# A change to a kernel

A Trainium2 kernel in raw Bass. Each change is traced through the code before it is run; then its result is given, and at the end why.

## The inputs

From the reference program:

~~~python
D_MODEL = 1024
BATCH = 1
SEQ = 1024
DEPTH = 1
DEC_BATCH = 8
DEC_SEQ = 4
PAST_LEN = 256
PAGE_SIZE = 128
HEAD_DIM = 64
W_FOX = D_MODEL // 4
W_NSA = D_MODEL // 4
W_HG = D_MODEL // 2
H_FOX = W_FOX // HEAD_DIM
H_NSA = W_NSA // HEAD_DIM
DK_HG = 128
DV_HG = 128
H_HG = W_HG // DV_HG
N_NSA_BRANCH_KV = 6
P_IN = 3 * W_FOX + H_FOX + W_NSA + N_NSA_BRANCH_KV * HEAD_DIM + 3 * H_NSA + 2 * H_HG * DK_HG + 2 * W_HG
Q_BLOCK = 128
FOX_FGATE_BIAS = 4.0
CMP_LEN = 32
CMP_STRIDE = 16
CMP_HIDDEN = 128
SLC_LEN = 64
SLC_TOPN = 16
N_LOCAL_FORCED = 2
WINDOW = 512
N_BUCKETS = 32
MAX_DIST = 128
HG_CHUNK = 64
N_EXPERTS = 16
N_GROUPS = 4
E_PER_GROUP = N_EXPERTS // N_GROUPS
TOPK = 2
D_EXPERT = 256
ALPHA = (2 * DEPTH) ** 0.25
BETA = (8 * DEPTH) ** -0.25
EPS = 1e-5
NEG = -1e30
BIG = 1e30
TINY = 1e-30
F32 = jnp.float32
kernel_name = 'hybrid_fox_nsa_hgrn2_grouped_moe_step'
~~~

The reference program's inputs, by name, type and shape:

~~~text
x_prompt: float32 [1, 1024, 1024]
x_sample: float32 [8, 4, 1024]
cache_fox_kv: float32 [1, 20, 128, 2, 4, 64]
cache_fox_logf: float32 [1, 20, 128, 4]
cache_nsa_kv: float32 [1, 20, 128, 4, 64]
state_nsa_win: float32 [1, 8, 256, 2, 64]
state_hgrn: float32 [1, 8, 4, 128, 128]
page_table: int32 [8, 2]
ln_in_g: float32 [1024]
ln_in_b: float32 [1024]
w_in: float32 [1, 1024, 3472]
b_in: float32 [1, 3472]
hg_lb_logits: float32 [1, 512]
hg_norm_g: float32 [1, 128]
nsa_cmp_w1: float32 [1, 2, 32, 64, 128]
nsa_cmp_w2: float32 [1, 2, 128, 64]
nsa_cmp_pe: float32 [1, 2, 32, 64]
rel_bias_table: float32 [32, 4]
w_out: float32 [1, 1024, 1024]
ln1_g: float32 [1, 1024]
ln1_b: float32 [1, 1024]
router_w: float32 [1024, 16]
router_bias: float32 [16]
exp_w1: float32 [1, 16, 1024, 256]
exp_w3: float32 [1, 16, 1024, 256]
exp_w2: float32 [1, 16, 256, 1024]
ln2_g: float32 [1, 1024]
ln2_b: float32 [1, 1024]
~~~

## The kernel

This version passes the check below. Parts that the changes do not touch are left out, as marked.

~~~python
import math
from contextlib import ExitStack
import numpy as np
import concourse.bass as bass
from concourse import mybir
F32 = mybir.dt.float32
I32 = mybir.dt.int32
ALU = mybir.AluOpType
ACT = mybir.ActivationFunctionType
AXX = mybir.AxisListType.X
P = 128
D = 1024
NC = D // P
SEQ = 1024
DB, DS = 8, 4
NS = DB * DS
NTOK = SEQ + NS
NT = 9
# ... lines 19 to 23 left out
HR = 64
HALVES = NE + (2 * NTOK - NE) // HR
SEG = HALVES // 4
TILES = HALVES // 2
SLOTS = HALVES * HR
NLIM = -(-NTOK // HR)
assert HALVES == 4 * SEG
ALPHA = 2 ** 0.25
EPS = 1e-5
# ... lines 33 to 41 left out
SLCW, WINW = 1151, 767
STRIPW = SLCW + WINW
HALF_GELU = NCMP + DB * NCMPS
# ... lines 45 to 50 stand in the diff
    return P if t < 8 else NS
def bucket(n):
    return n if n < 16 else min(31, 16 + int(np.float32(math.log(n / 16)) / math.log(8) * 16 + 1e-6))
CONST = {}
def shape_constants():
    parts, at = [], 0
    def put(name, a):
        nonlocal at
        full = np.zeros((P, a.shape[1]), np.float32)
# ... lines 60 to 71 left out
    q_of, bk = i // 32, i % 32
# ... lines 73 to 94 left out
    put("iota", np.tile(np.arange(P) * 1.0, (P, 1)))
    tokens = np.arange(NT)[None, :] * P + i[:, None]
    put("token_id", np.tile(np.where(tokens < NTOK, tokens, 0), (1, 2)))
# ... lines 98 to 118 left out
        self.nc, self.ctx, self.known = nc, ctx, known
        self.sems, self.count, self.at = {}, {}, {}
# ... lines 121 to 131 left out
class Engine:
    def __init__(self, ev, e, name):
        self.ev, self.e, self.name, self.jobs = ev, e, name, {}
    def stage(self, name):
        self.key = f"{name}_by_{self.name}"
    def at(self, event):
        key, n = self.ev.known[event] if self.ev.known else ("counting", 1)
        return self.ev.sem(key), n
    def own(self):
        return self.ev.sem(self.last), self.ev.count[self.last]
    def done(self, *events):
        self.last = self.key
        return self.ev.add(self.key, 1, events)
    def moved(self, key, event=None):
        return self.ev.add(key, 16, [event or key])
    def free(self, ring):
        n, depth = self.jobs.get(ring, -1) + 1, len(self.banks[ring])
        return self.at(("drained", ring, n - depth) if n >= depth else "ident_in")
    def emptied(self, ring):
        return self.at(("drained", ring, self.jobs[ring]))
    def bank(self, ring):
        n = self.jobs[ring] = self.jobs.get(ring, -1) + 1
        return self.banks[ring][n % len(self.banks[ring])]
    def filled(self, ring, *events):
        return self.done(("filled", ring, self.jobs[ring]), *events)
    def full(self, ring):
        return self.at(("filled", ring, self.jobs.get(ring, -1) + 1))
    def job(self, ring):
        return self.bank(ring)
    def drained(self, ring, *events):
        return self.done(("drained", ring, self.jobs[ring]), *events)
# ... lines 163 to 166 left out
def program(nc, ctx, I, O_, known):
    ev = Events(nc, ctx, known)
    arena = ctx.enter_context(nc.sbuf_tensor("arena", [P, 53200], F32))
    banks = {r: [ctx.enter_context(nc.psum_tensor(f"{r}{n}", [P, 512], F32))[:, :] for n in range(4)] for r in ("vec", "act")}
# ... lines 171 to 174 left out
    class Zone:
        def __init__(self, at):
            self.at = at
        def take(self, n, *shape, dt=F32):
            a = arena[:, self.at:self.at + n]
            self.at += n
            assert self.at <= 53200, self.at
            if dt is not F32:
                a = a.bitcast(dt)
            if len(shape) == 1:
                a = a.rearrange("p (a b) -> p a b", a=shape[0])
            if len(shape) == 2:
                a = a.rearrange("p (a b c) -> p a b c", a=shape[0], b=shape[1])
            return a
    def skew(base, offset, *dims):
        return bass.AP(base.tensor, base.offset + offset, [list(base.ap[0])] + [list(d) for d in dims])
    z = Zone(0)
    consts = z.take(CW)
# ... lines 193 to 199 stand in the diff
    fkv8, nkvg8 = z.take(512), z.take(400)
    GI = z.take(8 * 16, 8)
    pt_sb, tabX = z.take(16, dt=I32), z.take(H)
# ... lines 203 to 205 left out
    z = Zone(top)
# ... lines 207 to 260 left out
    X = z.take(NT * D, NT)
# ... lines 262 to 267 left out
    Ss = [zs.take(SK) for _ in range(4)]
    PTs = [zs.take(3 * (P + 16), 3) for _ in range(4)]
    fox_sums, sparse_sums = zs.take(512), zs.take(P)
    sg, sm, ss, gsel = zs.take(12), zs.take(8), zs.take(8), zs.take(4)
    assert zs.at <= attention_end, (zs.at, attention_end)
    x1T = z.take(NC * NTOK, NC)
# ... lines 274 to 280 stand in the diff
    rs, csum = zr.take(NT * NE, NT), zr.take(10 * NE, 10)
    KK = zk.take(DB * PAST, DB, NP)
    rb, rm, r1, r2, slot = (zr.take(NT * NE, NT) for _ in range(5))
# ... lines 284 to 287 left out
    c12, s12 = zr.take(2 * NT, 2), zr.take(2 * NT, 2)
    s_int, ek_int, change_int = zr.take(2 * NT, 2, dt=I32), zr.take(HALVES, dt=I32), zr.take(HALVES, dt=I32)
    row_of, tile_of, row_token = zr.take(2 * NT), zr.take(2 * NT), zr.take(TILES, dt=I32)
    row_int, tile_int = zr.take(2 * NT, dt=I32), zr.take(2 * NT, dt=I32)
    zi, zx = Zone(z.at), Zone(z.at)
    in_row, in_tile = zi.take(2 * NT * HR, 2 * NT), zi.take(2 * NT * HALVES, 2 * NT)
    rcmp = zi.take(HALVES * NE, HALVES)
# ... lines 295 to 301 stand in the diff
    ysb = [zy.take(D, 2) for _ in range(2)]
    w_blocks = [[(0, HQ + h * P, P), (P, HF + h * P, P), (2 * P, HG + h * P, P), (3 * P, HI + h * P, P)] for h in range(H)]
    w_blocks.append([x for h in range(H) for x in ((h * P, FQ + h * HD, HD), (h * P + HD, NQ + h * HD, HD))])
    w_blocks.append([(0, FK, 512)])
    w_blocks.append([(0, NKV, 396), (396, FF, 4)])
# ... lines 307 to 312 left out
    PAIRS = [(h, i, kinds) for h in range(H) for i in range(8) for kinds in (("fox", "slc"), ("win", "cmp"))]
    def unit_keys(kind, i):
        if kind == "cmp":
            return 0, min(8 * i + 7, NCMP), 1
        first = max(0, i - 4) if kind == "win" else 0
# ... lines 318 to 326 left out
    def bias_pieces(h, i, kind, a, n):
        first, L, _ = unit_keys(kind, i)
# ... lines 329 to 334 left out
        if kind == "win":
            blocks = local_blocks(i)[a > 0]
            return [(0, n, skew(strip_w[h % 2], WIN - P * i + blocks[0] * P, [2 * P, len(blocks)], [1, P]))]
# ... lines 338 to 340 left out
    def score_tiles(d):
        return Sw[d // 2 % 2] if d % 2 else S[d // 2 % 2]
    def turned_tiles(d):
# ... lines 344 to 349 stand in the diff
    x1_rows = nc.dram_tensor("x1_rows", (NTOK, D), F32, kind="Internal").ap()
    y_rows = nc.dram_tensor("y_rows", (SLOTS, D), F32, kind="Internal").ap()
    block = ctx.enter_context(nc.Block())
    def bcast(src, n):
        return bass.AP(src.tensor, src.offset, [[0, P], [1, n]])
    def after(k, n):
        return not isinstance(k, int) or k >= n
# ... lines 357 to 366 left out
    def _(e):
        E = Engine(ev, e, "sync")
        xp, xs = I["x_prompt"][0], I["x_sample"].rearrange("b t d -> (b t) d")
        for t in range(NT):
            e.dma_start(X1[:rows(t), t, :], xp[t * P:(t + 1) * P] if t < 8 else xs).then_inc(*E.moved(f"x{t}_in"))
            if t == 2:
                e.dma_start(ident, I["consts"][:, 0:P]).then_inc(*E.moved("ident_in"))
# ... lines 374 to 379 left out
        def load_w(k):
# ... lines 381 to 383 left out
            for a, c, n in ([w_blocks[0][x] for x in (1, 0, 2, 3)] if k == 0 else w_blocks[k]):
                e.dma_start(dst[:, :, a:a + n], w_view[:, :, c:c + n]).then_inc(*(E.moved(f"w{k % 2}_in", ("w_in", k)) if k else E.moved(f"first{a // P}_in", ("w_in", 0, a // P))))
        load_w(0)
        e.dma_start(consts[:, P:], I["consts"][:, P:]).then_inc(*E.moved("consts_in"))
        e.dma_start(ln_g, bcast(I["ln_in_g"], D)).then_inc(*E.moved("ln_in"))
        e.dma_start(ln_b, bcast(I["ln_in_b"], D)).then_inc(*E.moved("ln_in"))
# ... lines 390 to 399 left out
        e.wait_ge(*E.at("strip rows"))
        e.dma_start(strip_row, strip_tmp[0:H, :]).then_inc(*E.moved("strips_out", "strips stored"))
        load_w(1)
        e.wait_ge(*E.at("x_spill"))
        e.wait_ge(*E.at("strips stored"))
        for h in range(H):
            e.dma_start(strip_rows[h], bcast(strip_row[h], STRIPW)).then_inc(*E.moved("strips_spread", "strips spread"))
# ... lines 407 to 450 left out
        def load_wo(half, chunks):
            cols, name = slice(half * 512, half * 512 + 512), f"wo{half}_in"
            if chunks.start < 4:
                e.dma_start(Wo[half][0:64, chunks, :], wo_rows[0][:, chunks, cols]).then_inc(*E.moved(name))
                e.dma_start(Wo[half][64:128, chunks, :], wo_rows[1][:, chunks, cols]).then_inc(*E.moved(name))
            else:
                e.dma_start(Wo[half][:, chunks, :], wo_rows[2][:, chunks.start - 4:chunks.stop - 4, cols]).then_inc(*E.moved(name))
# ... lines 458 to 461 left out
        e.dma_start(ln_g, bcast(I["ln1_g"][0], D)).then_inc(*E.moved("ln1_in"))
        e.dma_start(ln_b, bcast(I["ln1_b"][0], D)).then_inc(*E.moved("ln1_in"))
# ... lines 464 to 474 left out
        def load_residual(t):
            e.dma_start(X[:rows(t), t, :], x_spill[:rows(t), t * D:(t + 1) * D]).then_inc(*E.moved(f"xres{t}_in"))
        load_residual(0)
        load_residual(1)
        for n in range(DB * NP):
            e.dma_start(skew(FoxK[:, n // NP, n % NP, :], 0, [DB * NP * 256, 2], [1, 256]), kvp[page_of(n)].rearrange("a p k x -> p (a k) x")).then_inc(*E.moved("fox_cache_in"))
# ... lines 481 to 490 left out
        e.wait_ge(*E.at("x1 normalised"))
        e.dma_start(ln_g, bcast(I["ln2_g"][0], D)).then_inc(*E.moved("ln2_in"))
        e.dma_start(ln_b, bcast(I["ln2_b"][0], D)).then_inc(*E.moved("ln2_in"))
        e.wait_ge(*E.at("experts known"))
# ... lines 495 to 502 left out
        e.wait_ge(*E.at("changes known"))
        def next_gate_up(j, p):
            first, second = ((stream, expert_at(stream, j), fresh_at(stream, j)) for stream in (p, 2 + p))
# ... lines 506 to 508 left out
        def next_down(j, p):
            first, second = ((stream, expert_at(stream, j), fresh_at(stream, j)) for stream in (p, 2 + p))
            e.wait_ge(msem["dn_filled"], 4 * j + 2 * p - 2)
            for stream, expert, fresh in (first, second):
# ... lines 513 to 516 left out
        with e.Fori(2, SEG) as j:
            next_gate_up(j, 0)
            next_down(j - 1, 1)
# ... lines 520 to 529 stand in the diff
        E = Engine(ev, e, "tensor")
        E.banks = banks
        mm = e.matmul
        E.stage("p1")
# ... lines 534 to 586 left out
        for n, piece in enumerate(pieces_of(0)):
            if n < 3:
                e.wait_ge(*E.at(("xT ready", n)))
# ... lines 590 to 744 left out
        def scores(d):
            h, i, kinds = PAIRS[d]
            for j, a, n in score_chunks(i, kinds):
                kind = kinds[j]
                first, L, nb = unit_keys(kind, i)
# ... lines 750 to 760 left out
        def transposes(d):
            h, i, kinds = PAIRS[d]
            e.wait_ge(*E.at(("probs", d)))
            for j, kind in enumerate(kinds):
                _, L, nb = unit_keys(kind, i)
# ... lines 766 to 772 left out
        def values(d):
# ... lines 774 to 784 left out
            else:
                bk = E.banks["summed"][0]
                first, L, nb = unit_keys("win", i)
# ... lines 788 to 1027 left out
        bk = E.bank("vec")
        n = NT * NE
        mm(bk[:, 0:n], C["before"], rm.rearrange("p t n -> p (t n)"), start=True, stop=False)
        mm(bk[:, 0:n], ones, csum[:, 0:NT, :].rearrange("p t n -> p (t n)"), start=False, stop=True)
        mm(bk[:, n:n + NE], ones, csum[:, NT, :], start=True, stop=True).then_inc(*E.filled("vec"))
        e.wait_ge(*E.free("vec"))
        bk = E.bank("vec")
        for x in range(2 * NT):
            e.wait_ge(*E.at(("rows placed", x // NT)))
# ... lines 1037 to 1042 stand in the diff
                e.wait_ge(msem["xt_by_act"], k)
                e.wait_ge(msem["xt_by_vec"], k)
            for half in range(2):
                for c in range(4):
                    last = e.transpose(xt_bank[half][:, c * P:(c + 1) * P], xg[buffer][:, 4 * half + c, :], ident)
                last.then_inc(msem["xt_filled"], 1)
        def turn_hidden(k, b):
# ... lines 1050 to 1052 left out
            e.transpose(ht_bank[:, P:2 * P], hid[b][:, P:2 * P], ident).then_inc(msem["ht_filled"], 1)
# ... lines 1054 to 1065 left out
        def down(k, j, p):
# ... lines 1067 to 1069 left out
            for half, done in enumerate(("y_left", "y_right")):
                e.wait_ge(msem[done], k + 1)
                for f in range(2):
                    for g in range(2):
                        o, slot = slice(HR * g, HR * g + HR), (2 * g + p + 1) % 4
                        last = mm(dn_bank[half][o], hT[p][:, f, o], Wd[:, slot, f, half * 512:(half + 1) * 512], start=f == 0, stop=f == 1)
                last.then_inc(msem["dn_filled"], 1)
# ... lines 1077 to 1082 stand in the diff
            gate_up(2 * i + 1, i, 1)
            down(2 * i, i, 0)
            turn_rows(2 * i + 3, 1, 1 if odd else 3)
            turn_hidden(2 * i + 1, 1)
            gate_up(2 * i + 2, i + 1, 0)
            down(2 * i + 1, i, 1)
        two_tiles(0, False)
        with e.Fori(0, SEG // 2 - 1) as i:
            two_tiles(2 * i + 1, True)
            two_tiles(2 * i + 2, False)
        turn_hidden(TILES - 2, 0)
        gate_up(TILES - 1, SEG - 1, 1)
# ... lines 1095 to 1113 stand in the diff
        E.banks = banks
        act = e.activation
        def roots(g):
            r = rstd[:, GROUPS[g][0]:GROUPS[g][-1] + 1]
            e.wait_ge(*E.at(("variances", "ln0", g)))
            act(r, r, ACT.Sqrt).then_inc(*E.done(("rstd", "ln0", g)))
        def turned(g, rings=("vec", "act")):
            a, n = GROUPS[g][0] * P, sum(rows(t) for t in GROUPS[g])
            for c in range(NC):
                ring = "act" if c % 2 else "vec"
                if ring in rings:
                    e.wait_ge(*E.full(ring))
                    bk = E.job(ring)
                    act(xT[:, c, a:a + n], bk[:, 0:n], ACT.Identity, bias=lncol[:, 1, c:c + 1], scale=lncol[:, 0, c:c + 1]).then_inc(*E.drained(ring, ("xT ready", g)))
# ... lines 1128 to 1134 left out
        e.wait_ge(*E.at(("eps", 0)))
        act(rstd[:, 0:1], eps_col, ACT.Sqrt).then_inc(*E.done("root table"))
        for a in range(0, STRIPW, 512):
# ... lines 1138 to 1140 left out
            act(strip_tmp[0:H, a:a + n], bk[0:H, 0:n], ACT.Identity, scale=-1.0).then_inc(*E.drained("act", "strip rows"))
# ... lines 1142 to 1150 left out
        def projected(k, m, third):
# ... lines 1152 to 1154 left out
            if k < H:
                dst = (HQs, HZ, HY)[m][k % 2]
                act(dst[:, a:a + n], bk[:, 0:n], ACT.Identity, bias=bcol[:, 4 * m + k:4 * m + k + 1]).then_inc(*E.drained("act", ("projected", k, m)))
# ... lines 1158 to 1163 left out
            last.then_inc(*E.drained("act", "QT ready"))
        def softplus(h):
# ... lines 1166 to 1168 left out
            act(ke, ke, ACT.Exp, scale=-1.0).then_inc(*E.done())
            e.wait_ge(*E.own())
            act(ke, ke, ACT.Ln, bias=1.0).then_inc(*E.done(("softplus", h)))
# ... lines 1172 to 1246 left out
        act(LF, LF, ACT.Exp, scale=-1.0).then_inc(*E.done())
        e.wait_ge(*E.own())
        act(LF, LF, ACT.Ln, bias=1.0).then_inc(*E.done("fox softplus"))
# ... lines 1250 to 1266 left out
        def sums(d):
            h, i, _ = PAIRS[d]
# ... lines 1269 to 1271 left out
        for it in range(n + 3):
# ... lines 1273 to 1278 left out
            if 0 <= d < n:
                h, i, kinds = PAIRS[d]
                for j, kind in enumerate(kinds):
                    _, L, nb = unit_keys(kind, i)
# ... lines 1283 to 1292 left out
            if it < n:
                h, i, kinds = PAIRS[it]
                for j, kind in enumerate(kinds):
                    _, L, _ = unit_keys(kind, i)
# ... lines 1297 to 1300 left out
        def rstd_of(tag, t):
            r = rstd[:rows(t), t:t + 1]
            e.wait_ge(*E.at(("variance", tag, t)))
            act(r, r, ACT.Ln).then_inc(*E.done())
            e.wait_ge(*E.own())
            act(r, r, ACT.Exp, scale=-0.5).then_inc(*E.done(("rstd", tag, t)))
# ... lines 1307 to 1316 left out
        def sample_exps():
            for k in range(4):
                e.wait_ge(*E.at(("sample scores", k)))
                x = Ss[k][:, 0:(SK if k < 3 else NCMPS)]
                act(x, x, ACT.Exp, bias=sm[:, k:k + 1], accum_out=ss[:, k:k + 1]).then_inc(*E.done(("sample exp", k)))
        def sample_probs_turned():
            for k in range(4):
                e.wait_ge(*E.full("act"))
                bk = E.job("act")
                if k < 3:
                    e.copy(PTs[k][:, 0:2, 0:P], bk[:, 0:2 * P].rearrange("p (c n) -> p c n", c=2)).then_inc(*E.done())
                    e.copy(PTs[k][:NS, 2, 0:P], bk[:NS, 2 * P:3 * P]).then_inc(*E.drained("act"))
# ... lines 1329 to 1375 left out
        def gate_exp(k, b):
# ... lines 1377 to 1379 left out
            act(eb[b], gu_bank[b][:, 0:FE], ACT.Exp, scale=-1.0).then_inc(msem["exp_done"], 1)
        def hidden_turned(k, b):
            e.wait_ge(msem["ht_filled"], k + 1)
            e.copy(hT[b], ht_bank[:, 0:2 * P].rearrange("p (c n) -> p c n", c=2)).then_inc(msem["ht_done"], 1)
        e.wait_ge(*E.at("row tokens"))
# ... lines 1385 to 1404 stand in the diff
        E.banks = banks
        tt, ts, stt, cp = e.tensor_tensor, e.tensor_scalar, e.scalar_tensor_tensor, e.tensor_copy
        def transposed(dst, tag, tiles=range(NT)):
            for t in tiles:
                r = rows(t)
                e.wait_ge(*E.full("vec"))
                bk = E.job("vec")
# ... lines 1412 to 1417 stand in the diff
                r = rows(t)
                e.wait_ge(*E.at(f"x{t}_in"))
                for half in range(2):
                    e.bn_stats(stats[:r, t, 6 * half:6 * half + 6], X1[:r, t, 512 * half:512 * half + 512]).then_inc(*E.done())
            e.wait_ge(*E.own())
            for t in tiles:
                r = rows(t)
                e.bn_aggr(mv[:r, t, :], stats[:r, t, :]).then_inc(*E.done())
# ... lines 1426 to 1429 left out
            ts(r, mv[:, tiles[0]:tiles[-1] + 1, 1], EPS, None, ALU.add).then_inc(*E.done(("variances", "ln0", g)))
            e.wait_ge(*E.at(("rstd", "ln0", g)))
            e.reciprocal(r, r).then_inc(*E.done())
            e.wait_ge(*E.own())
            for t in tiles:
                x, r = X1[:rows(t), t, :], rows(t)
                ts(x, x, mv[:r, t, 0:1], rstd[:r, t:t + 1], ALU.subtract, ALU.mult).then_inc(*E.done(("x normal", t)))
        e.wait_ge(*E.at("ln_in"))
        def gain_and_shift(g):
            e.wait_ge(*E.at(("x transposed pe", g)))
            for t in GROUPS[g]:
                x, r = X1[:rows(t), t, :], rows(t)
                tt(x, x, ln_g[:r], ALU.mult).then_inc(*E.done())
                e.wait_ge(*E.own())
                tt(x, x, ln_b[:r], ALU.add).then_inc(*E.done(("x scaled", t)))
# ... lines 1445 to 1449 left out
        for c in range(0, NC, 2):
            e.wait_ge(*E.full("vec"))
            bk = E.job("vec")
            ts(xT[:, c, a:a + n], bk[:, 0:n], lncol[:, 0, c:c + 1], lncol[:, 1, c:c + 1], ALU.mult, ALU.add).then_inc(*E.drained("vec", "xT by vec"))
# ... lines 1454 to 1460 left out
        e.memset(skew(reset, 0, [P, 8]), 0.0).then_inc(*E.done())
        e.memset(skew(reset, SEQ, [DS, DB]), 0.0).then_inc(*E.done())
        e.wait_ge(*E.at("attn_in"))
        ts(bcolq[:, 1, :], bcolq[:, 0, :], -HD ** -0.5, None, ALU.mult).then_inc(*E.done())
        e.wait_ge(*E.own())
        ts(bcolq[:, 0, :], bcolq[:, 0, :], HD ** -0.5, None, ALU.mult).then_inc(*E.done("bcolq ready"))
# ... lines 1467 to 1469 left out
        for h in range(H):
# ... lines 1471 to 1475 left out
            stt(lev[0], hz, 0.0, ke, ALU.min, ALU.subtract).then_inc(*E.done())
            e.wait_ge(*E.own())
            tt(hk, lev[0], hz, ALU.subtract).then_inc(*E.done(("g-z", h)))
# ... lines 1479 to 1710 left out
        def add_halves(d):
            h, i, _ = PAIRS[d]
# ... lines 1713 to 1721 left out
        for it in range(n + 3):
# ... lines 1723 to 1775 left out
        def sample_scores():
            e.wait_ge(*E.own())
            for k in range(4):
                w = SK if k < 3 else NCMPS
                bias = f_bias if k == 0 else s_bias[:, 0:SK] if k < 3 else s_bias[:, SK:SKC]
# ... lines 1781 to 1843 left out
        def step(ins, *ev_):
            ins.then_inc(*E.done(*ev_))
            e.wait_ge(*E.own())
# ... lines 1847 to 1853 left out
        def route(tiles):
# ... lines 1855 to 1871 left out
            limit = gm_.rearrange("p t g -> p (t g)").unsqueeze(2).to_broadcast([P, 4 * n, 4])
# ... lines 1873 to 1923 left out
        bk = E.job("vec")
# ... lines 1925 to 1937 left out
        tt(slot, bk[:, 0:NT * NE].rearrange("p (t n) -> p t n", n=NE), cnt.unsqueeze(1).to_broadcast(b3), ALU.add).then_inc(*E.drained("vec"))
# ... lines 1939 to 1943 left out
        i18 = s_int.rearrange("p n t -> p (n t)")
        step(cp(i18, s18))
        for dst, whole, op, by in ((tile_of, tile_int, ALU.logical_shift_right, 6), (row_of, row_int, ALU.bitwise_and, HR - 1)):
            step(ts(whole, i18, by, None, op))
            step(cp(dst, whole))
        for n in range(2):
            x = slice(n * NT, (n + 1) * NT)
            for dst, width, at in ((in_tile, HALVES, tile_of), (in_row, HR, row_of)):
                w = [P, NT, width]
                step(tt(dst[:, x], C["iota"][:, 0:width].unsqueeze(1).to_broadcast(w), at[:, x].unsqueeze(2).to_broadcast(w), ALU.is_equal))
                if dst is in_tile:
                    step(tt(dst[:, x], dst[:, x], C["token_id"][:, x].unsqueeze(2).to_broadcast(w), ALU.mult))
            E.ev.at[("rows placed", n)] = (E.key, E.ev.count[E.key])
        step(tt(change[:, 1:], ek[:, 1:], ek[:, 0:HALVES - 1], ALU.not_equal))
        step(cp(change_int[:, 1:], change[:, 1:]), "changes known")
        e.wait_ge(*E.full("vec"))
        bk = E.job("vec")
# ... lines 1961 to 1966 stand in the diff
        step(tt(rt1, c12[:, 0, :], c12[:, 1, :], ALU.add))
        step(ts(rt1, rt1, TINY, None, ALU.max))
        step(e.reciprocal(rt1, rt1))
        step(stt(c12, c12, 1 / ALPHA, rt1.unsqueeze(1).to_broadcast([P, 2, NT]), ALU.mult, ALU.mult), "weights known")
        def rows_turned(k, b):
# ... lines 1972 to 1974 left out
            cp(xgT[b][:, 4:8, :], xt_bank[1].rearrange("p (c n) -> p c n", c=4)).then_inc(msem["xt_by_vec"], 1)
        def silu(k, b):
            g, u = gu_bank[b][:, 0:FE], gu_bank[b][:, FE:]
            e.wait_ge(msem["exp_done"], k + 1)
            ts(eb[b], eb[b], 1.0, None, ALU.add).then_inc(msem["silu_steps"], 1)
            e.wait_ge(msem["silu_steps"], 3 * k + 1)
            e.reciprocal(eb[b], eb[b]).then_inc(msem["silu_steps"], 1)
            e.wait_ge(msem["silu_steps"], 3 * k + 2)
            tt(eb[b], eb[b], g, ALU.mult).then_inc(msem["silu_steps"], 1)
            e.wait_ge(msem["silu_steps"], 3 * k + 3)
            tt(hid[b], eb[b], u, ALU.mult).then_inc(msem["hidden_done"], 1)
# ... lines 1986 to 2036 stand in the diff
        tt = e.tensor_tensor
        e.dma_start(tab33[0:32, :], I["rel_bias_table"]).then_inc(*E.moved("tab_in"))
        e.dma_start(tab33[32:33, :], I["masked_row"]).then_inc(*E.moved("tab_in"))
        e.dma_start(onehot[0:33, :], I["bucket_rows"]).then_inc(*E.moved("tab_in"))
        for t in range(NT):
            e.wait_ge(*E.at(("x scaled", t)))
            e.dma_start(x_spill[:rows(t), t * D:(t + 1) * D], X1[:rows(t), t, :]).then_inc(*E.moved("x_spill"))
        E.stage("hgrn")
        for h in range(H):
# ... lines 2046 to 2057 left out
            e.dma_start(O_["new_hgrn_p"][0, 0, h], Sall[:, 8, :]).then_inc(*E.moved("hgrn_out", ("states stored", h)))
            e.wait_ge(*E.at(("new states", h)))
            e.dma_start(O_["new_hgrn_s"][0, :, h].rearrange("b d v -> d b v"), VM).then_inc(*E.moved("hgrn_out", ("states stored", h)))
        E.stage("p2b")
        for b in range(DB):
            e.dma_start(O_["new_nsa_win_s"][0, b, 0:PAST - DS].rearrange("t k d -> t (k d)"), I["state_nsa_win"][0, b, DS:].rearrange("t k d -> t (k d)")).then_inc(*E.moved("kv_out"))
        e.wait_ge(*E.at("fkv ready"))
        e.wait_ge(*E.at("nkvg ready"))
        e.wait_ge(*E.at("LF ready"))
        e.dma_start(O_["new_fox_kv_p"][0, 0].rearrange("(t p) k h d -> p t (k h d)", p=P), fkv).then_inc(*E.moved("kv_out"))
        e.dma_start(O_["new_nsa_kv_p"][0, 0].rearrange("(t p) k d -> p t (k d)", p=P), nkvg[:, :, 0:256]).then_inc(*E.moved("kv_out"))
        e.dma_start(O_["new_nsa_win_p"][0, 0].rearrange("(t p) k d -> p t (k d)", p=P), nkvg[:, 4:8, 256:384]).then_inc(*E.moved("kv_out"))
        e.dma_start(O_["new_fox_logf_p"][0, 0].rearrange("(t p) h -> p t h", p=P), LF[:, 0:8, :]).then_inc(*E.moved("kv_out"))
        e.dma_start(O_["new_fox_kv_s"][0].rearrange("b t k h d -> (b t) (k h d)"), fkv8[:NS]).then_inc(*E.moved("kv_out"))
        e.dma_start(O_["new_nsa_kv_s"][0].rearrange("b t k d -> (b t) (k d)"), nkvg8[:NS, 0:256]).then_inc(*E.moved("kv_out"))
        e.dma_start(O_["new_fox_logf_s"][0].rearrange("b t h -> (b t) h"), LF[:NS, 8, :]).then_inc(*E.moved("kv_out"))
        for b in range(DB):
            e.dma_start(O_["new_nsa_win_s"][0, b, PAST - DS:].rearrange("t k d -> t (k d)"), nkvg8[DS * b:DS * b + DS, 256:384]).then_inc(*E.moved("kv_out"))
        E.stage("attn")
        for d, (h, i, kinds) in enumerate(PAIRS):
            if d % 16 == 0:
                if h == 0:
                    e.wait_ge(*E.at(("cumf", h)))
                    tt(foxdiag[h % 2], cumf[h % 2].rearrange("p (t k) -> p t k", t=8), C["diagmask"].unsqueeze(1).to_broadcast([P, 8, P]), ALU.add).then_inc(*E.done(("foxdiag", h)))
            if d % 16 == 9 and h + 1 < H:
                e.wait_ge(*E.at(("cumf", h + 1)))
                tt(foxdiag[(h + 1) % 2], cumf[(h + 1) % 2].rearrange("p (t k) -> p t k", t=8), C["diagmask"].unsqueeze(1).to_broadcast([P, 8, P]), ALU.add).then_inc(*E.done(("foxdiag", h + 1)))
# ... lines 2085 to 2087 left out
        e.wait_ge(*E.at(("states stored", H - 1)))
        for x in (QS, QSall, QN, LFn, *(p[:, :, P:] for p in PTs)):
            e.memset(x, 0.0).then_inc(*E.done("sample zeros"))
        E.stage("moe")
        for t in range(NT):
            e.wait_ge(*E.at(("x1", t)))
            e.dma_start(x1_rows[t * P:t * P + rows(t)], X[:rows(t), t, :]).then_inc(*E.moved("x1_stored", "x1 stored"))
        def fetch(k):
            e.indirect_dma_start(xg[k % 4].rearrange("p c n -> p (c n)"), None, x1_rows,
                                 bass.IndirectOffsetOnAxis(ap=row_token[:, k % 2 * SEG + k // 2:k % 2 * SEG + k // 2 + 1], axis=0)).then_inc(msem[f"x{k % 2}_loaded"], 16)
# ... lines 2098 to 2106 stand in the diff
        fetch(1)
        for k in range(TILES):
# ... lines 2109 to 2130 stand in the diff
           ("new_hgrn_p", (1, 1, H, P, P)), ("new_fox_kv_s", (1, DB, DS, 2, H, HD)), ("new_fox_logf_s", (1, DB, DS, H)),
           ("new_nsa_kv_s", (1, DB, DS, 4, HD)), ("new_nsa_win_s", (1, DB, PAST, 2, HD)), ("new_hgrn_s", (1, DB, H, P, P))]
def kernel(**inputs):
# ... lines 2134 to 2138 left out
    known = None
    for _ in range(2):
        nc = bacc.Bacc("TRN2", target_bir_lowering=False, num_devices=1)
        t_in = {n: nc.dram_tensor(f"in_{n}", a.shape, mybir.dt.from_np(a.dtype), kind="ExternalInput").ap() for n, a in arrays.items()}
        t_out = {n: nc.dram_tensor(f"out_{n}", s, F32, kind="ExternalOutput").ap() for n, s in OUTPUTS}
        known = build(nc, t_in, t_out, known)
    r = run_bass_kernel_spmd(nc, [{f"in_{n}": a for n, a in arrays.items()}], core_ids=[0])
    return tuple(r.results[0][f"out_{n}"] for n, _ in OUTPUTS)
~~~

## The check

Each version is built for the chip and then run in the instruction-level simulator with its race detector on. The run must end, and the outputs must be finite and agree with the reference within bounds. A version can fail by a data race, a semaphore race, a deadlock, NaN or inf, wrong values, a read of memory that it has not written, or a refusal by the build. The simulator fills memory that was never written with NaN and refuses most reads of bytes that still belong to an earlier tile.

## Change 1, to the kernel above

~~~diff
--- before.py
+++ after.py
@@ -45,6 +45,7 @@
 GELU = 2 * HALF_GELU
 WINDOWS = NTOK // 16 + 16 * DB - 1
 ROUTED = (range(0, 4), range(4, 6), range(6, 9))
+FIRST = 17
 SK = PAST + NS
 SKC = SK + NCMPS
 def rows(t):
@@ -193,7 +194,7 @@
     C = {n: consts[:, a:a + w] for n, (a, w) in CONST.items()}
     ident, ones = C["ident"], C["ones"]
     ln_g, ln_b = z.take(D), z.take(D)
-    eps_col = z.take(1)
+    eps_col, eps_out = z.take(1), z.take(1)
     stats, mv, rstd = z.take(NT * 12, NT), z.take(NT * 2, NT), z.take(NT)
     LF, GT, tmp9 = z.take(NT * 4, NT), z.take(NT * 12, NT), z.take(NT * 16, NT)
     QTs = z.take(H * NS, H)
@@ -274,7 +275,7 @@
     Wgu = Zone(z.at - 4096).take(4 * NC * 512, 4, NC)
     z.take(3 * NC * 512)
     Wd = Zone(body - 4 * NTOK).take(4 * 2 * D, 4, 2)
-    gathered = Zone(z.at - 12288).take(8 * D, 8)
+    pair = [[X[:, 4 + 2 * (n % 2) + m, :] if n < 7 else X[:, 2 * (n - 7) + m, :] for m in range(2)] for n in range(NT)]
     rbias, rw = zr.take(NE), zr.take(NC * 32, NC)
     zk = Zone(53200 - DB * PAST)
     assert zr.at <= zk.at
@@ -295,7 +296,14 @@
     hid, hT = [zx.take(FE) for _ in range(2)], [zx.take(2 * P, 2) for _ in range(2)]
     eb = [zx.take(FE) for _ in range(2)]
     xg = [X[:, n, :].rearrange("p (c n) -> p c n", c=NC) for n in range(4)]
-    weigh = zx.take(2 * NT * P, 2, NT)
+    in_turn, before_it, upto = (zx.take(TILES * 8, TILES) for _ in range(3))
+    in_place, ordered = zx.take(8 * P, 8), zx.take(8 * 40, 8, 5)
+    marks = ordered.rearrange("p t v n -> p (t v n)")[:, 0:TILES * 8]
+    turn_slot = zx.take(2 * NT)
+    turn, over_turn, totals, starts = zx.take(2 * NT), zx.take(2 * NT), zx.take(TILES), zx.take(TILES)
+    last_turn, place, place_tile, place_row = (zx.take(8) for _ in range(4))
+    place_int, tile8_int, row8_int = (zx.take(8, dt=I32) for _ in range(3))
+    order_int, order_c = zx.take(24, 3, dt=I32), zx.take(16, 2)
     assert zx.at <= attention_end + NC * D + 824
     zy = Zone(body + 4 * NTOK + NT * D)
     xgT = [zy.take(D, NC) for _ in range(2)]
@@ -344,6 +352,7 @@
         return PTw if d % 2 else PT
     xt_bank, ht_bank = (banks["act"][0], banks["vec"][0]), banks["act"][1]
     gu_bank, dn_bank = (banks["vec"][1], banks["vec"][2]), (banks["act"][2], banks["vec"][3])
+    order_bank = banks["act"][3]
     msem = {n: ctx.enter_context(nc.semaphore(f"moe_{n}")) for n in
             ("x0_loaded", "x1_loaded", "gu0_loaded", "gu1_loaded", "gu2_loaded", "gu3_loaded", "d0_loaded", "d1_loaded", "d2_loaded", "d3_loaded", "xt_filled", "xt_by_act", "xt_by_vec", "gu_filled", "exp_done",
              "silu_steps", "hidden_done", "ht_filled", "ht_done", "dn_filled", "y_left", "y_right", "y0_stored", "y1_stored")}
@@ -520,10 +529,10 @@
             next_gate_up(j, 1)
             next_down(j, 0)
         next_down(SEG - 1, 1)
-        yp, ys = O_["y_prompt"][0], O_["y_sample"].rearrange("b t d -> (b t) d")
-        for t in range(NT):
-            e.wait_ge(*E.at(("y normalised", t)))
-            e.dma_start(yp[t * P:(t + 1) * P] if t < 8 else ys, X[:rows(t), t, :]).then_inc(*E.moved("y_out"))
+        e.wait_ge(*E.at(("y normalised", 8)))
+        e.dma_start(O_["y_sample"].rearrange("b t d -> (b t) d"), pair[8][1][:NS]).then_inc(*E.moved("y_out"))
+        for n in range(6, 8):
+            e.wait_ge(*E.at(("rows out", n)))
         e.wait_ge(*E.at("y_out"))
     @block.tensor
     def _(e):
@@ -1037,6 +1046,12 @@
             for g in range(2):
                 last = mm(bk[HR * g:HR * g + HR, 0:TILES], in_row[:, x, :], in_tile[:, x, TILES * g:TILES * (g + 1)], start=x == 0, stop=x == 2 * NT - 1)
         last.then_inc(*E.filled("vec"))
+        e.wait_ge(*E.emptied("act"))
+        e.wait_ge(*E.at("turns counted"))
+        n = TILES * 8
+        mm(order_bank[:, 0:n], C["before"], in_turn.rearrange("p k t -> p (k t)"), start=True, stop=False)
+        mm(order_bank[:, 0:n], ones, before_it.rearrange("p k t -> p (k t)"), start=False, stop=True)
+        mm(order_bank[:, n:n + TILES], ones, upto[:, :, 7], start=True, stop=True).then_inc(*E.done("turns summed"))
         def turn_rows(k, b, buffer):
             e.wait_ge(msem[f"x{b}_loaded"], 8 * k - 8 * b + 16)
             if after(k, 1):
@@ -1077,6 +1092,10 @@
         turn_rows(0, 0, 0)
         turn_rows(1, 1, 1)
         gate_up(0, 0, 0)
+        e.wait_ge(*E.at("places known"))
+        for t in range(8):
+            last = mm(order_bank[:, 256:296], in_place[:, t, :], ordered[:, t].rearrange("p v n -> p (v n)"), start=t == 0, stop=t == 7)
+        last.then_inc(*E.done("order known"))
         def two_tiles(i, odd):
             turn_rows(2 * i + 2, 0, 0 if odd else 2)
             turn_hidden(2 * i, 0)
@@ -1095,19 +1114,6 @@
         down(TILES - 2, SEG - 1, 0)
         turn_hidden(TILES - 1, 1)
         down(TILES - 1, SEG - 1, 1)
-        E.stage("combine")
-        e.wait_ge(*E.at("weights spread"))
-        e.wait_ge(msem["y_right"], TILES + 1)
-        for t in range(NT):
-            r = rows(t)
-            e.wait_ge(*E.at(("gathered", t)))
-            for half in range(2):
-                o = slice(half * 512, half * 512 + 512)
-                e.wait_ge(*E.free("vec"))
-                bk = E.bank("vec")
-                for n in range(2):
-                    last = mm(bk[:r], weigh[:r, n, t, 0:r], gathered[:r, 2 * (t % 4) + n, o], start=n == 0, stop=n == 1)
-                last.then_inc(*E.filled("vec", ("combined", t)))
     @block.scalar
     def _(e):
         E = Engine(ev, e, "scalar")
@@ -1385,20 +1391,33 @@
         rows_turned(0, 0)
         rows_turned(1, 1)
         gate_exp(0, 0)
+        def deviation(n):
+            r = P if n < 8 else NS
+            e.wait_ge(*E.at(("variance", "ln2", n)))
+            act(rstd[:r, n:n + 1], mv[:r, n, 1:2], ACT.Sqrt, bias=eps_out[:r]).then_inc(*E.done(("deviation", n)))
         def two_tiles(i):
             for b in range(2):
                 k = 2 * i + 1 + b
                 rows_turned(k + 1, b)
                 hidden_turned(k - 1, b)
+                if isinstance(k, int) and k >= FIRST + 2:
+                    deviation(k - FIRST - 2)
                 gate_exp(k, 1 - b)
         two_tiles(0)
-        with e.Fori(1, TILES // 2 - 1) as i:
+        with e.Fori(1, FIRST // 2 + 1) as i:
+            two_tiles(i)
+        for i in range(FIRST // 2 + 1, TILES // 2 - 1):
             two_tiles(i)
         hidden_turned(TILES - 2, 0)
+        deviation(TILES - FIRST - 3)
         gate_exp(TILES - 1, 1)
         hidden_turned(TILES - 1, 1)
-        for t in range(NT):
-            rstd_of("ln2", t)
+        for n in range(TILES - FIRST - 2, NT):
+            if n >= 6:
+                r, scale = (P, order_c[:, 0, n:n + 1]) if n < 8 else (NS, c12[:NS, 0, n:n + 1])
+                e.wait_ge(*E.at(("gathered", n)))
+                act(pair[n][0][:r], pair[n][0][:r], ACT.Copy, scale=scale).then_inc(*E.done(("first weighed", n)))
+            deviation(n)
     @block.vector
     def _(e):
         E = Engine(ev, e, "vector")
@@ -1412,6 +1431,7 @@
                 cp(dst[:, 0:4, t * P:t * P + r], bk.rearrange("p (c n) -> p c n", c=4)[:, :, 0:r]).then_inc(*E.drained("vec", tag))
         E.stage("ln0")
         e.memset(eps_col, EPS).then_inc(*E.done(("eps", 0)))
+        e.memset(eps_out, EPS / ALPHA ** 2).then_inc(*E.done(("eps", 1)))
         e.memset(mv, 1.0).then_inc(*E.done())
         for g, tiles in enumerate(GROUPS):
             for t in tiles:
@@ -1961,6 +1981,24 @@
         cp(row_token, bk[:, 0:TILES]).then_inc(*E.drained("vec", "row tokens"))
         for n in ("hidden_done", "ht_done", "y_left", "y_right"):
             e.sem_inc(msem[n], 1)
+        step(ts(over_turn, tile_of, float(SEG), 1.0 - 2 * SEG, ALU.is_ge, ALU.mult))
+        step(stt(turn, tile_of, 2.0, over_turn, ALU.mult, ALU.add))
+        for limit, less in ((2 * SEG, 2 * SEG + 1), (3 * SEG, 2 * SEG - 1)):
+            step(ts(over_turn, tile_of, float(limit), -float(less), ALU.is_ge, ALU.mult))
+            step(tt(turn, turn, over_turn, ALU.add))
+        step(tt(last_turn, turn[:, 0:8], turn[:, NT:NT + 8], ALU.max))
+        e.memset(marks, 1.0).then_inc(*E.done())
+        e.wait_ge(*E.own())
+        e.memset(skew(marks, 0, [8, TILES]), 0.0).then_inc(*E.done())
+        step(ts(over_turn, tile_of, 2.0 * SEG, float(HR), ALU.is_ge, ALU.mult))
+        step(stt(over_turn, turn, float(P), over_turn, ALU.mult, ALU.add))
+        step(tt(turn_slot, over_turn, row_of, ALU.add))
+        step(cp(i18, turn_slot))
+        slots = turn_slot.rearrange("p (n t) -> p n t", n=2)
+        w = [P, TILES, 8]
+        step(tt(in_turn, C["iota"][:, 0:TILES].unsqueeze(2).to_broadcast(w), last_turn.unsqueeze(1).to_broadcast(w), ALU.is_equal))
+        step(e.tensor_tensor_scan(upto.rearrange("p k t -> p (k t)"), marks, in_turn.rearrange("p k t -> p (k t)"), 0.0, ALU.mult, ALU.add))
+        step(tt(before_it, upto, in_turn, ALU.subtract), "turns counted")
         for n, r in enumerate((r1, r2)):
             step(tt(rb, r, rs, ALU.mult))
             step(e.tensor_reduce(c12[:, n, :], rb, AXX, ALU.add))
@@ -1986,51 +2024,78 @@
         def output(k, b, buffer):
             rows_ = xg[buffer].rearrange("p c n -> p (c n)")
             if after(k, 2):
-                e.wait_ge(msem[f"y{b}_stored"], 16 * k - 16 * b)
+                e.wait_ge(msem[f"y{b}_stored"], 8 * k - 8 * b)
             for half, done in enumerate(("y_left", "y_right")):
                 e.wait_ge(msem["dn_filled"], 2 * k + 1 + half)
                 stt(ysb[b][:, half, :], rows_[:, half * 512:half * 512 + 512], ALPHA, dn_bank[half], ALU.mult, ALU.add).then_inc(msem[done], 1)
+        def places():
+            w = [P, TILES, 8]
+            e.wait_ge(*E.at("turns summed"))
+            step(cp(totals, order_bank[:, TILES * 8:TILES * 9]))
+            step(e.tensor_tensor_scan(starts, ones[:, 0:TILES], totals, 0.0, ALU.mult, ALU.add))
+            step(tt(starts, starts, totals, ALU.subtract))
+            step(tt(before_it, order_bank[:, 0:TILES * 8].rearrange("p (k t) -> p k t", t=8), starts.unsqueeze(2).to_broadcast(w), ALU.add))
+            step(tt(before_it, before_it, in_turn, ALU.mult))
+            step(e.tensor_reduce(place, before_it.rearrange("p k t -> p t k"), AXX, ALU.add))
+            step(cp(place_int, place))
+            step(ts(tile8_int, place_int, 7, None, ALU.logical_shift_right))
+            step(ts(row8_int, place_int, P - 1, None, ALU.bitwise_and))
+            step(cp(place_tile, tile8_int))
+            step(cp(place_row, row8_int))
+            w = [P, 8, P]
+            step(tt(in_place, C["iota"].unsqueeze(1).to_broadcast(w), place_row.unsqueeze(2).to_broadcast(w), ALU.is_equal))
+            w = [P, 8, 8]
+            for v, column in enumerate((C["token_id"], slots[:, 0], slots[:, 1], c12[:, 0], c12[:, 1])):
+                step(tt(ordered[:, :, v, :], C["iota"][:, 0:8].unsqueeze(1).to_broadcast(w), place_tile.unsqueeze(2).to_broadcast(w), ALU.is_equal))
+                step(tt(ordered[:, :, v, :], ordered[:, :, v, :], column[:, 0:8].unsqueeze(2).to_broadcast(w), ALU.mult))
+            E.ev.at["places known"] = (E.key, E.ev.count[E.key])
+        def finish(n):
+            r = P if n < 8 else NS
+            a, b = (x[:r] for x in pair[n])
+            c = order_c[:, :, n:n + 1] if n < 8 else c12[:NS, :, n:n + 1]
+            e.wait_ge(*E.at(("gathered", n)))
+            if n < 6:
+                step(ts(a, a, c[:, 0], None, ALU.mult))
+            else:
+                e.wait_ge(*E.at(("first weighed", n)))
+            step(stt(b, b, c[:, 1], a, ALU.mult, ALU.add))
+            for half in range(2):
+                e.bn_stats(stats[:r, n, 6 * half:6 * half + 6], b[:, 512 * half:512 * half + 512]).then_inc(*E.done())
+            e.wait_ge(*E.own())
+            step(e.bn_aggr(mv[:r, n, :], stats[:r, n, :]), ("variance", "ln2", n))
+            if n == 0:
+                e.wait_ge(*E.at("ln2_in"))
+            step(stt(b, b, mv[:r, n, 0:1], ln_g[:r], ALU.subtract, ALU.mult))
+            e.wait_ge(*E.at(("deviation", n)))
+            step(e.reciprocal(rstd[:r, n:n + 1], rstd[:r, n:n + 1]))
+            step(stt(b, b, rstd[:r, n:n + 1], ln_b[:r], ALU.mult, ALU.add), ("y normalised", n))
         rows_turned(0, 0)
         rows_turned(1, 1)
+        places()
         silu(0, 0)
+        e.wait_ge(*E.at("order known"))
+        step(cp(order_int, order_bank[:, 256:280].rearrange("p (v n) -> p v n", v=3)))
+        step(cp(order_c, order_bank[:, 280:296].rearrange("p (v n) -> p v n", v=2)), "order ready")
         def two_tiles(i, odd):
             for b in range(2):
                 k = 2 * i + 1 + b
                 rows_turned(k + 1, b)
+                if isinstance(k, int) and k >= FIRST + 2:
+                    finish(k - FIRST - 2)
                 silu(k, 1 - b)
                 output(k - 1, b, 2 * odd + b)
         two_tiles(0, False)
-        with e.Fori(0, TILES // 4 - 1) as i:
+        with e.Fori(0, FIRST // 4) as i:
             two_tiles(2 * i + 1, True)
             two_tiles(2 * i + 2, False)
+        for i in range(FIRST // 2 + 1, TILES // 2 - 1):
+            two_tiles(i, i % 2 == 1)
+        finish(TILES - FIRST - 3)
         silu(TILES - 1, 1)
         output(TILES - 2, 0, 2)
         output(TILES - 1, 1, 3)
-        E.stage("combine")
-        def last_step(t):
-            x, r = X[:rows(t), t, :], rows(t)
-            e.wait_ge(*E.at(("rstd", "ln2", t)))
-            stt(x, x, rstd[:r, t:t + 1], ln_b[:r], ALU.mult, ALU.add).then_inc(*E.done(("y normalised", t)))
-        e.wait_ge(*E.at("ln2_in"))
-        for t in range(NT):
-            r, sums = rows(t), []
-            for half in range(2):
-                e.wait_ge(*E.full("vec"))
-                sums.append(E.job("vec"))
-                e.bn_stats(stats[:r, t, 6 * half:6 * half + 6], sums[half][:r]).then_inc(*E.done())
-            e.wait_ge(*E.own())
-            e.bn_aggr(mv[:r, t, :], stats[:r, t, :]).then_inc(*E.done())
-            e.wait_ge(*E.own())
-            ts(rstd[:r, t:t + 1], mv[:r, t, 1:2], EPS / ALPHA ** 2, None, ALU.add).then_inc(*E.done(("variance", "ln2", t)))
-            E.jobs["vec"] -= 1
-            for half in range(2):
-                o = slice(half * 512, half * 512 + 512)
-                stt(X[:r, t, o], sums[half][:r], mv[:r, t, 0:1], ln_g[:r, o], ALU.subtract, ALU.mult).then_inc(*E.drained("vec"))
-                E.jobs["vec"] += 1 - half
-            e.wait_ge(*E.own())
-            if t:
-                last_step(t - 1)
-        last_step(NT - 1)
+        for n in range(TILES - FIRST - 2, NT):
+            finish(n)
     @block.gpsimd
     def _(e):
         E = Engine(ev, e, "gpsimd")
@@ -2098,9 +2163,17 @@
         def store(k):
             e.wait_ge(msem["y_left"], k + 2)
             e.wait_ge(msem["y_right"], k + 2)
-            for g in range(2):
-                at = HR * ((2 * g + k % 2) * SEG + k // 2)
-                e.dma_start(y_rows[at:at + HR].rearrange("p (c n) -> p c n", c=2), ysb[k % 2][HR * g:HR * g + HR]).then_inc(msem[f"y{k % 2}_stored"], 16)
+            e.dma_start(y_rows[k * P:(k + 1) * P].rearrange("p (c n) -> p c n", c=2), ysb[k % 2]).then_inc(msem[f"y{k % 2}_stored"], 16)
+        def stored(k):
+            for m in (k - 1, k):
+                e.wait_ge(msem[f"y{m % 2}_stored"], 16 * (m // 2 + 1))
+        def gather(n, r, slots):
+            done = min(FIRST + n, TILES) * P
+            for m in range(2):
+                e.indirect_dma_start(pair[n][m][:r], None, y_rows[0:done], bass.IndirectOffsetOnAxis(ap=slots[:r, m, n:n + 1], axis=0)).then_inc(*E.moved(f"gather{n % 2}", ("gathered", n)))
+        def scatter(n):
+            e.wait_ge(*E.at(("y normalised", n)))
+            e.indirect_dma_start(O_["y_prompt"][0], bass.IndirectOffsetOnAxis(ap=order_int[:, 0, n:n + 1], axis=0), pair[n][1], None).then_inc(*E.moved(f"scatter{n % 2}", ("rows out", n)))
         e.wait_ge(*E.at("row tokens"))
         e.wait_ge(*E.at("x1 stored"))
         fetch(0)
@@ -2109,22 +2182,27 @@
             if k + 2 < TILES:
                 e.wait_ge(msem["xt_filled"], 2 * k + 2)
                 fetch(k + 2)
+            if k >= FIRST + 3:
+                scatter(k - FIRST - 3)
+            if k == FIRST + 1:
+                e.wait_ge(*E.at("order ready"))
+            if k >= FIRST + 1:
+                stored(k - 2)
+                if k >= FIRST + 3:
+                    e.wait_ge(*E.at(("rows out", k - FIRST - 3)))
+                gather(k - FIRST - 1, P, order_int[:, 1:3])
             if k:
                 store(k - 1)
-            if k == 3:
-                e.wait_ge(*E.at("weights known"))
-            if 3 <= k < 3 + NT:
-                for n in range(2):
-                    e.tensor_scalar(weigh[:, n, k - 3, :], ident, c12[:, n, k - 3:k - 2], None, ALU.mult).then_inc(*E.done("weights spread"))
+        scatter(TILES - FIRST - 3)
         store(TILES - 1)
-        for b in range(2):
-            e.wait_ge(msem[f"y{b}_stored"], 32 * (TILES // 2))
-        for t in range(NT):
-            if t >= 4:
-                e.wait_ge(*E.at(("combined", t - 4)))
-            for n in range(2):
-                e.indirect_dma_start(gathered[:rows(t), 2 * (t % 4) + n, :], None, y_rows,
-                                     bass.IndirectOffsetOnAxis(ap=s_int[:rows(t), n, t:t + 1], axis=0)).then_inc(*E.moved(f"gather{t % 4}", ("gathered", t)))
+        e.wait_ge(*E.at(("rows out", TILES - FIRST - 3)))
+        stored(TILES - 2)
+        gather(TILES - FIRST - 1, P, order_int[:, 1:3])
+        stored(TILES - 1)
+        gather(TILES - FIRST, P, order_int[:, 1:3])
+        gather(NT - 1, NS, s_int)
+        for n in range(TILES - FIRST - 2, NT - 1):
+            scatter(n)
     return dict(ev.at)
 OUTPUTS = [("y_prompt", (1, SEQ, D)), ("y_sample", (DB, DS, D)), ("new_fox_kv_p", (1, 1, SEQ, 2, H, HD)),
            ("new_fox_logf_p", (1, 1, SEQ, H)), ("new_nsa_kv_p", (1, 1, SEQ, 4, HD)), ("new_nsa_win_p", (1, 1, WIN, 2, HD)),
~~~

### Trace

1. Hunks in order.
   - `FIRST = 17`, a constant. `eps_out` is one new column.
   - `gathered` goes. `pair` names X tiles 4..7 for n<7, X0/X1 for n=7 and X2/X3 for n=8.
   - `weigh` goes. Routing scratch is taken from `zx`.
   - `order_bank = banks["act"][3]`.
   - Sync: it stores only the sample rows and waits on "rows out" 6 and 7.
   - Tensor: it adds the "turns summed" and "order known" matmuls. The combine stage goes.
   - Scalar: it adds `deviation`, a loop split and "first weighed".
   - Vector: it adds the `eps_out` memset, turn arithmetic, `places`, `finish` and the loop split. `output` now waits `8 * k - 8 * b`.
   - Gpsimd: one store per tile, plus `stored`, `gather`, `scatter` and a new tail. The gather key goes from `gather{t % 4}` to `gather{n%2}`.

2. Constants. HALVES = 16 + 2096//64 = 48, SEG = 12, TILES = 24, SLOTS = 3072. `zx` takes 1536 + 576 + 1344 + 198 = 3654 columns, less than the 1536 + 2304 that stood before.

3. Does `turn` match the new `y_rows` layout? Tile 5 gives 10. Tile 13 gives 26-23 = 3. Tile 24 gives 48-23-25 = 0. Tile 37 gives 74-23-25-23 = 3. Half g of tile k holds half-index (2g+k%2)*12+k//2, so these agree. `turn_slot` = 128*turn + 64*(tile>=24) + row, and `y_rows[k * P:(k + 1) * P]` is written from partitions 64g+row. Consistent.

4. Is `place` a bijection? `before` times `in_turn` counts lower partitions at the same t, `ones` times `before_it` counts all partitions at smaller t, and `starts` adds earlier turns. `marks` is 0 at each t=0, so the scan restarts per turn. The places run 0..1023.

5. Can a gather index exceed `done = min(FIRST + n, TILES) * P`? The tiles from 17+n on hold at most 128*(7-n) tokens, so at least 128*(n+1) tokens finish before them. Group n therefore lies inside the bound for every routing.

6. PSUM. `order_bank` uses columns 0:192, 192:216 and then 256:296, 1184 bytes of a 2 KiB bank. The third matmul's start=True clears bits but not data (the Trainium skill, PSUM page), and the first group is already complete. `e.wait_ge(*E.emptied("act"))` precedes the first write. Vector reads after "turns summed". The tensor engine's second use waits "places known", after those reads. No other MoE bank is act3.

7. Overlap in `zx`. If the left-out line between takes nothing, `in_turn` lies over `in_tile`. The tensor engine's reads of `in_tile` end before the vector engine drains that bank into `row_token`, which precedes the new writes. `before_it` is rewritten only after "turns summed". `ordered` follows the last use of `marks`.

8. Loops. Scalar `Fori(1, 9)` covers k=3..18, and vector `Fori(0, 4)` covers i=1..8. Python loops then cover i=9,10, k=19..22, giving deviation and finish 0..3. Number 4 follows, then 5..8. `isinstance(k, int)` keeps counted events out of the hardware loops.

9. Stores. Before output(18), 8*18 = 144 = nine stores of tiles 0..16. Before output(19), 152-8 = 144, tiles 1..17. One store per parity is in flight. At k=18, `stored(16)` asks y1 for 128 (tiles 1..15) and y0 for 144 (tiles 0..16), and store(17) is issued later, so the counts are unambiguous. Gather 0 reads rows below 17*128 while store 17 writes above.

10. Deadlock? Gather 0 is issued at k=18 and finish(0) runs in vector's k=19 trip. Scatter 0 at k=20 needs it. Gather 2 at k=20 needs store 18, whose output is in vector's k=19 trip after finish(0). The last trip, k=23, needs finish(3) and tile 21, both already reachable. No cycle appears.

11. Buffer reuse. Gather n+2 overwrites pair n only after "rows out" n, for n=0..4. Gather 7 writes X0/X1 after `stored(TILES - 1)`, so outputs 20 and 21 have read them. Gather 8 writes X2/X3 after outputs 22 and 23.

12. Gather semaphores. Each gather issues two DMAs of 16, so a group adds 32. `gather0` serves n = 0, 2, 4, 6, 8 with event values 32, 64, 96, 128, 160. For 0 against 2, rows out 0 stands between, and that follows finish(0), which waited at 32. The same closes 2/4 and 4/6. `gather1` serves 1, 3, 5, 7 with values 32, 64, 96, 128.

13. What separates 6 from 8? The tail reads `gather(TILES - FIRST - 1, ...)` (6), `stored(TILES - 1)`, `gather(TILES - FIRST, ...)` (7), `gather(NT - 1, NS, s_int)` (8). `stored(23)` concerns only stores, and store 23 was issued before gather 6. No line waits for gathered 6, first weighed 6 or y normalised 6. Gathers 6 and 8 can both be in flight on `gather0`.

14. The waiters for 6 are scalar's "first weighed" and vector's `finish(6)`, both at 128. With `gather0` at 96 + 28 and four engine completions from gather 8, 128 is reached while gather 6's last rows are missing. The Trainium skill's DMA page says two DMAs in flight sharing a semaphore let the later one's early completions fill the earlier one's count. It also says placing them on one queue does not order completion. Removed with the old code was `e.wait_ge(*E.at(("combined", t - 4)))`, which kept each key to one outstanding group.

15. Gather 7 against 5 on `gather1`: gather 7 is issued after stored(23), hence after output(23), but vector calls `finish(5)` after output(23). Gather 5 is issued at k=23, and neither rows out 4 nor store 23 depends on it. Its 96 can therefore be filled by gather 7 too, the same fault met one group earlier.

16. Scatters. Rows out 0..4 are each waited before the next scatter. After that only 6 and 7 are waited, each the final value of its key, so those counts are sound. Scatters 5, 6 and 7 overlap in flight but write distinct rows; how the detector bounds an indirect destination is not shown.

17. `finish` and `deviation`: variance precedes Sqrt, which precedes the reciprocal, with a wait each. `ln2_in` is awaited at n=0. `order_c` is ready before gather 0 is issued.

18. Ranking: the arithmetic, layout and space hold. The structural fault is the unguarded sharing of `gather1` by 5 and 7 and of `gather0` by 6 and 8, where intermediate values are waited on. The forecast is a semaphore race. The remaining doubt is whether the checker treats gathers of one queue as ordered.

Verdict before the run: it fails with a semaphore race (chance of passing: 30 in 100).

### Result

The version failed with a semaphore race.

~~~text
SemaphoreRace: Activation (I-8267) waits for semaphore $203 gather0 >= 128, which can be met by Pool (I-11840) (incremented it to 112), Pool (I-11843) (incremented it to 128) and also by Pool (I-11854) (incremented it to 144), Pool (I-11857) (incremented it to 160): on hardware the wait may pass after either.
~~~

## Trying a fix

Steps 13 and 14 found this. Activation's wait is `("first weighed", 6)`: `gather0` 112 and 128 are group 6's two gathers, 144 and 160 group 8's. Step 15's pair, groups 5 and 7 on `gather1`, has the same slip; wider key rotation cures both.

~~~diff
--- before.py
+++ after.py
@@ -2171,5 +2171,5 @@
             done = min(FIRST + n, TILES) * P
             for m in range(2):
-                e.indirect_dma_start(pair[n][m][:r], None, y_rows[0:done], bass.IndirectOffsetOnAxis(ap=slots[:r, m, n:n + 1], axis=0)).then_inc(*E.moved(f"gather{n % 2}", ("gathered", n)))
+                e.indirect_dma_start(pair[n][m][:r], None, y_rows[0:done], bass.IndirectOffsetOnAxis(ap=slots[:r, m, n:n + 1], axis=0)).then_inc(*E.moved(f"gather{n % 4}", ("gathered", n)))
         def scatter(n):
             e.wait_ge(*E.at(("y normalised", n)))
~~~

Groups sharing a key are now four apart. Group n+4 for n = 0..4 is issued after Pool has waited for rows out n, hence after the wait of `finish(n)`; groups 5 to 8 have no successor. Two more semaphores are needed, but the two `combine` stage keys are gone. Waits and issue order stay, so no new deadlock arises. The remaining risk is scatters 5, 6 and 7, in flight together into `y_prompt`, which the detector may judge conservatively. Chance of passing: 77 in 100.

The patched version passed the check.

With `gather{n % 4}` the check reports no race; the version was not run on a chip. The patch cures the fault, adding two semaphores and no wait. Two readings in the cause are false. "has the same slip": store 23, issued after gather 5 and awaited before gather 7, covers gather 5. "Activation's wait is": the wait is for `("gathered", 6)`, and `("first weighed", 6)` is signalled afterwards.

## Why change 1 failed

The deciding rule is in the Trainium skill's DMA page: the increments of two DMAs in flight on one semaphore can mix, and one queue does not order their completion. Before the change, the wait for `("combined", t - 4)` stood between two users of a key. The Pool tail has no such wait between gathers 6 and 8: `stored(TILES - 1)` waits on store 23, which was issued before gather 6. By that page a chip could scale stale rows of `pair[6][0]`. No chip was run.

The trace in hindsight. The forecast was right, and steps 13 and 14 decided it.

Step 15 is false in "Its 96 can therefore be filled by gather 7 too". Gather 7 follows `stored(TILES - 1)`, and store 23 was issued after gather 5. The DMA page says a semaphore write lands only after every earlier write from that SDMA engine, and a Pool DMA posts on all 16. Store 23's full count thus covers gather 5. Step 18 repeats the error, and so does the cause of the try. The message names only groups 6 and 8.

The patched version gives 5 and 7 separate keys as well, which is harmless but was not needed.

The result settles step 18's doubt: the checker does not take the increments of two Pool gathers in flight on one semaphore as ordered. Step 4 leaned on the left-out definition of `before`. Step 7's "If the left-out line between takes nothing" supposes a line that is not there: everything from `zi, zx = Zone(z.at), Zone(z.at)` to `in_turn` is printed.

To carry over. When a change makes gathers share semaphores in rotation, check each two successive users of one key where the earlier one's count is waited for, above all in the unrolled tail. Some wait, or an explicit drain of Pool, before the later issue must order the later increments after the earlier ones, or after the wait that counts the earlier ones. Scatters 5 and 7 share a key without such a wait and are sound, since only the key's last value is waited for there. A wait on another DMA helps only if that DMA was issued after the earlier gather.
